# A change to a kernel

A Trainium2 kernel in raw Bass. Each change is traced through the code before it is run; then its result is given, and at the end why.

## The inputs

From the reference program:

~~~python
D_MODEL = 1024
BATCH = 1
SEQ = 1024
DEPTH = 1
DEC_BATCH = 8
DEC_SEQ = 16
PAST_LEN = 256
CHUNK = 64
N_HEADS_A = 16
HEAD_DIM = 64
D_ATT = N_HEADS_A * HEAD_DIM
D_RNN = D_MODEL
N_RNN_BLOCKS = 16
RNN_BLOCK = D_RNN // N_RNN_BLOCKS
CONV_WIDTH = 4
RGLRU_C = 8.0
N_GROUPS = 4
EXPERTS_PER_GROUP = 8
N_EXPERTS = N_GROUPS * EXPERTS_PER_GROUP
TOP_K = 2
D_EXPERT = 512
Q_BLOCK = 128
MOE_BLOCK = 128
FORGET_BIAS_INIT = 2.0
EPS = 1e-6
D_IN = 3 * D_ATT + N_HEADS_A + 2 * D_RNN
SPLITS = [D_ATT, 2 * D_ATT, 3 * D_ATT, 3 * D_ATT + N_HEADS_A, 3 * D_ATT + N_HEADS_A + D_RNN]
kernel_name = 'fox_rglru_hmoe_stream_step'
~~~

The reference program's inputs, by name, type and shape:

~~~text
x_prompt: float32 [1, 1024, 1024]
x_sample: float32 [8, 16, 1024]
cache_k: float32 [1, 8, 256, 16, 64]
cache_v: float32 [1, 8, 256, 16, 64]
cache_logf: float32 [1, 8, 256, 16]
state_conv: float32 [1, 8, 3, 1024]
state_h: float32 [1, 8, 1024]
c_prompt: float32 [1, 1024]
c_sample: float32 [8, 1024]
w_mod: float32 [1, 1024, 6144]
b_mod: float32 [1, 6144]
norm1: float32 [1, 1024]
w_in: float32 [1, 1024, 5136]
b_f: float32 [1, 16]
conv_w: float32 [1, 4, 1024]
conv_b: float32 [1, 1024]
w_r: float32 [1, 16, 64, 64]
b_r: float32 [1, 1024]
w_i: float32 [1, 16, 64, 64]
b_i: float32 [1, 1024]
rglru_lambda: float32 [1, 1024]
w_gate: float32 [1, 1024, 2048]
b_gate: float32 [1, 2048]
w_pa: float32 [1, 1024, 1024]
w_pb: float32 [1, 1024, 1024]
w_out: float32 [1, 1024, 1024]
norm2: float32 [1, 1024]
w_rg: float32 [1, 1024, 4]
b_rg: float32 [1, 4]
w_re: float32 [1, 1024, 32]
b_re: float32 [1, 32]
w1: float32 [1, 32, 1024, 512]
w3: float32 [1, 32, 1024, 512]
w2: float32 [1, 32, 512, 1024]
norm_f: float32 [1024]
~~~

## The kernel

This version passes the check below. Parts that the changes do not touch are left out, as marked.

~~~python
from contextlib import ExitStack
import concourse.bass as bass
from concourse import mybir
from concourse.alu_op_type import AluOpType as ALU
F32 = mybir.dt.float32
I32 = mybir.dt.int32
U32 = mybir.dt.uint32
F32R = mybir.dt.float32r
ACT = mybir.ActivationFunctionType
AX_X = mybir.AxisListType.X
P = 128
D = 1024
CH = D // P
SEQ = 1024
DB, DS = 8, 16
SMP = DB * DS
TOK = SEQ + SMP
NT = TOK // P
PT_ = SEQ // P
PAST = 256
LK = PAST + DS
H, HD = 16, 64
NC_ = DB + 1
G3 = 3
NG = TOK // G3
# ... lines 26 to 35 left out
R_CW, R_CB, R_BR, R_BI, R_LAM, R_BG, R_H0, R_CV = 0, 4, 5, 6, 7, 8, 10, 18
NR = 42
class Steps:
    def __init__(self, eng, sem):
        self.eng, self.sem, self.base, self.n = eng, sem, 0, 0
# ... lines 41 to 47 left out
def trunk(nc, a, o):
    (y_p, y_s, k_p, v_p, lf_p, cv_p, h_p, k_s, v_s, lf_s, cv_s, h_s) = o
    with ExitStack() as ctx:
        sems = {}
        def sem(name):
            if name not in sems:
                sems[name] = nc.alloc_semaphore(name=name)
            return sems[name]
# ... lines 56 to 70 left out
        WR = sb("weights", [P, 8192])
        def view(region, off, *dims):
            n = 1
            for d in dims:
                n *= d
            assert off + n <= region.shape[1], (off, n)
            v = region[:, off:off + n]
            if len(dims) == 2:
                v = v.rearrange("p (x y) -> p x y", x=dims[0])
            if len(dims) == 3:
                v = v.rearrange("p (x y z) -> p x y z", x=dims[0], y=dims[1])
            return v
# ... lines 83 to 99 left out
        causal16 = sb("causal16", [P, DS])
        cT = sb("cT", [P, CH, 32])
        pT = sb("pT", [P, CH, NR])
# ... lines 103 to 109 left out
        F_d = dram("F_d", [H, SEQ])
# ... lines 111 to 115 left out
        PS = ctx.enter_context(nc.psum_tensor("PS", [P, 8, 512], F32))
# ... lines 117 to 122 left out
        def tcols(t):
            return bass.ds(SEQ, P) if t is None else bass.ds(t * P, P)
        def mix_tile(at):
            return mix_d.rearrange("(c p) t -> p c t", p=P)[:, :, bass.ds(at, P)]
# ... lines 127 to 130 left out
        def mod_load(e, dst, piece, name):
            cols = bass.ds(piece * D, D)
            e.dma_start(dst[0], cut(spread(mod_d[0:1, cols]), dst[0])).then_inc(sem(name), 16)
            for b in range(DB):
                e.dma_start(dst[1][b * DS:(b + 1) * DS], cut(spread(mod_d[b + 1:b + 2, cols], DS), dst[1])).then_inc(sem(name), 16)
        MOD_LOAD = 16 * NC_
        hc = sb("hc", [P, CH, 36])
# ... lines 138 to 143 left out
        columns_ = hc[:].rearrange("p c n -> p (c n)")
# ... lines 145 to 153 left out
        TOKENS = ((0, 512), (512, 768), (768, SEQ))
        h_order = [(0, 0), (1, 0), (0, 1), (1, 1)] + [(c, g) for c in range(2, CH) for g in range(2)] + [(c, 2) for c in range(CH)]
        h_place = {what: k for k, what in enumerate(h_order)}
# ... lines 157 to 161 left out
        wv = [view(R, 0, CH, 512) for R in (WR, R4)]
        wvh = [part(f"wv_hi{j}", n, 4096, CH, 512) for j, n in enumerate(("weights", "region4"))]
        wvl = [part(f"wv_lo{j}", n, 0, CH, 512) for j, n in enumerate(("weights", "region4"))]
# ... lines 165 to 170 left out
        Fs = view(WR, 2048 + 2 * TOK, DB, LK)[0:H]
        lfT = sb("lfT", [P, NT, H])
        clf = sb("clf", [P, DB, 2, H])
        wq, wk = view(WR, 0, CH, P), view(WR, 1024, CH, P)
        wqh, wkh = part("wq_hi", "weights", 2048 + 4 * TOK, CH, P), part("wk_hi", "mixtmp", (2 + NT) * P, CH, P)
        wql, wkl = part("wq_lo", "weights", 0, CH, P), part("wk_lo", "weights", 1024, CH, P)
        ob = [view(WR, 3072 + 4 * TOK + 2 * P * s, 2 * P) for s in range(2)]
        qb, kb = ([view(WR, 2048 + TOK * (2 * j + k), TOK) for j in range(2)] for k in range(2))
# ... lines 179 to 185 left out
        cache_at = [view(WR, 2048 * j, 2, D) for j in range(4)]
# ... lines 187 to 194 left out
        def cache_in(e, n, rows_, name):
            v, r = cache_at[n], rows_.rearrange("(t p) h d -> p t (h d)", p=P)
            for k in range(2):
                half = r[:, k, :] if len(v.shape) == 3 else r[:, k, :].rearrange("p (x n) -> p x n", x=v.shape[2])
                e.dma_start(v[:, k], half).then_inc(sem(name), 16)
        kcT = [view(R4, CH * LK * j, CH, LK) for j in range(2)]
        v16 = [view(R4, 2 * CH * LK + D * j, D)[0:DS, :] for j in range(2)]
# ... lines 202 to 205 left out
        oas = view(mixtmp, 2048, CH, SMP)
        osb = [view(mixtmp, 1536 + 2 * P * j, 2, P) for j in range(2)]
        XW = 3 + SEQ + DB * (DS + 3)
        wx = [view(WR, 2048 * k, CH, P) for k in range(2)]
        wxh = [part(f"wx_hi{k}", "weights", 2048 * k + 1024, CH, P) for k in range(2)]
        wxl = [part(f"wx_lo{k}", "weights", 2048 * k, CH, P) for k in range(2)]
# ... lines 212 to 217 stand in the diff
        gel = [view(R4, 2368 + TOK * (2 + j), TOK) for j in range(2)]
        hb = view(R4, 2368 + 4 * TOK, TOK)
        hrow = qTs[:].rearrange("p c n -> p (c n)")[0:36, :]
        t8 = sb("t8", [P, DB])
        sp8 = sb("sp8", [P, CH])
        kT_lo = nc.alloc_sbuf_tensor_at("kT_lo", [P, D], F32R, offset=at["kTs"])[:, :].rearrange("p (c n) -> p c n", c=CH)
        wm = [view(WR, 2048 * s, CH, P) for s in range(4)] + [kTs]
        wmh = [part(f"wm_hi{s}", "weights", 2048 * s + 1024, CH, P) for s in range(4)] + [part("wm_hi4", "region4", 2368 + 2 * TOK, CH, P)]
# ... lines 226 to 232 left out
        LEAD = 3
        XS = G3 * CH
# ... lines 235 to 241 left out
        mix_slot = [first_slots[k] if k < 2 * LEAD else {"ob": 2 * (x in (XS - 3, XS - 1)), "oa": 1 + 2 * (x in (XS - 3, XS - 1)), "gate": 2 + q}[kind] for k, (kind, x, q) in enumerate(mix_order)]
        mix_turn = [mix_slot[:k].count(mix_slot[k]) for k in range(len(mix_order))]
        mix_place = {what: k for k, what in enumerate(mix_order)}
        wo_first = {k: 2 * n for n, k in enumerate(k for k, what in enumerate(mix_order) if what[0] != "gate" and what[1] in (XS - 5, XS - 4))}
        mt_first = {k: n for n, k in enumerate(k for k, what in enumerate(mix_order) if what[1] == XS - 2 and what[0] != "gate")}
        def panel_bank(k):
            kind, x, q = mix_order[k]
            return (2 + 2 * (x % 2) + q) if kind == "gate" else (0, 6)[x % 2] + q
        def panel_used(k):
            return sem(f"wm_mm{mix_slot[k]}"), mix_turn[k] + 1
# ... lines 252 to 263 left out
        h2 = [view(WR, D * j, D) for j in range(2)]
        h2T = [columns(obT, 768 + P * j) for j in range(2)]
        junk, N2 = view(WR, 2 * D, D), view(WR, 3 * D, D)
# ... lines 267 to 325 left out
        ewl = [part(f"ew_lo{u}", n, UNIT * k, 4, 512) for u, (n, _, k) in enumerate(raw_at)]
        ewh = [part(f"ew_hi{u}", n, UNIT * k, 4, 512) for u, (n, k) in enumerate(hi_at)]
        xg = [view(WR, D * j, D) for j in range(2)]
        xTh, xTl = part("xT_hi", "weights", D * 2, CH, P), part("xT_lo", "weights", D * 3, CH, P)
        yo = [view(WR, D * (4 + j), D) for j in range(2)]
        hs, hh_ = view(WR, D * 6, DE), view(WR, D * 6 + DE, DE)
# ... lines 332 to 346 left out
        y01 = [[view(R, D * t, D) for t in range(PT_)] + [view(WR, D * k, D)] for k, R in enumerate((R1, R2))]
# ... lines 348 to 359 left out
        copy, tt, ts, stt = nc.vector.tensor_copy, nc.vector.tensor_tensor, nc.vector.tensor_scalar, nc.vector.scalar_tensor_tensor
        act, mm, tr = nc.scalar.activation, nc.tensor.matmul, nc.tensor.transpose
# ... lines 362 to 375 left out
        with nc.Block() as block:
            @block.sync
            def _(e):
# ... lines 379 to 396 left out
                for r, nm in ((R_CB, "conv_b"), (R_BR, "b_r"), (R_BI, "b_i"), (R_LAM, "rglru_lambda")):
                    e.dma_start(prow[r:r + 1, :], a[nm]).then_inc(sem("p_in"), 16)
# ... lines 399 to 427 left out
                for hh in range(P // DS):
                    e.dma_start(causal16[hh * DS:(hh + 1) * DS, :], causal[0:DS, 0:DS]).then_inc(sem("c16_in"), 16)
# ... lines 430 to 444 left out
                e.wait_ge(sem("q0_mm"), G3)
                e.dma_start(wq, w_in[:, :, W_Q + P:W_Q + 2 * P]).then_inc(sem("wq_in"), 16)
                e.wait_ge(sem("k0_mm"), G3)
                e.dma_start(wk, w_in[:, :, W_K + P:W_K + 2 * P]).then_inc(sem("wk_in"), 16)
                e.wait_ge(sem("c16_in"), 16 * (P // DS))
# ... lines 450 to 483 left out
            def _(e):
# ... lines 485 to 487 left out
                act(csig, crow, ACT.Sigmoid).then_inc(sem("c_sig"), 1)
                def rms_tile(t):
# ... lines 490 to 494 left out
                    act(rms1[:, t:t + 1], ssq1[:, t:t + 1], ACT.Sqrt, scale=1.0 / D, bias=eps).then_inc(sem("rms"), 1)
# ... lines 496 to 498 left out
                def put_h(k):
                    c, g = h_order[k]
                    cols = slice(*TOKENS[g])
# ... lines 502 to 504 left out
                    act(hTh[:, c, cols], xT[:, c, cols], ACT.Identity, scale=A1[:, c, 0:1], bias=B1[:, c, 0:1]).then_inc(sem("h_hi"), 1)
# ... lines 506 to 540 left out
                act(hTh[:, :, SEQ:TOK], h_samp.rearrange("p (c n) -> p c n", c=CH), ACT.Copy).then_inc(sem("h_hi"), 1)
# ... lines 542 to 549 left out
                for n in range(G3):
                    e.wait_ge(sem("f_mm"), n + 1)
                    act(fa[:, n * NG:(n + 1) * NG], PS[LO_AT:LO_AT + H, 4 + n, 0:NG], ACT.Copy).then_inc(sem("f_low"), 1)
                e.wait_ge(sem("pT"), 1)
                act(t8[:], pT[:, :, R_LAM], ACT.Abs).then_inc(sem("sp"), 1)
# ... lines 555 to 561 left out
                act(t8[:], t8[:], ACT.Ln, bias=ones[:, 0:1]).then_inc(sem("sp"), 1)
                e.wait_ge(sem("fa"), 2)
                act(fa, fa, ACT.Ln, bias=ones[0:H, 0:1]).then_inc(sem("fa"), 1)
# ... lines 565 to 574 left out
                for n in range(G3):
# ... lines 576 to 580 left out
            def _(e):
# ... lines 582 to 585 left out
                copy(cT[:, :, 0:NC_], PS[:, 6, 0:CH * NC_].rearrange("p (c r) -> p c r", c=CH)).then_inc(sem("cT"), 1)
                copy(col[:, 0:2 * CH], PS[:, 6, CH * NC_:CH * NC_ + 2 * CH]).then_inc(sem("col"), 1)
# ... lines 588 to 594 left out
                def put_x(t):
                    e.wait_ge(sem("xn_T"), t + 1)
                    copy(xT[:, :, t * P:(t + 1) * P], banks(turn_bank[t], 2).rearrange("p (c n) -> p c n", c=CH)).then_inc(sem("xc_D"), 1)
                def put_sums(m):
                    e.wait_ge(sem("mod_mm"), m + 1)
                    copy(mpart[m % 2], PS[:, 7, :]).then_inc(sem("mod_ev"), 1)
# ... lines 601 to 607 left out
                def put_h(k):
                    c, g = h_order[k]
                    cols = slice(*TOKENS[g])
# ... lines 611 to 616 left out
                    ts(full, xT[:, c, cols], A1[:, c, 0:1], B1[:, c, 0:1], ALU.mult, ALU.add).then_inc(sem("h_f"), 1)
                    e.wait_ge(sem("h_f"), k + 1)
                    e.wait_ge(sem("h_hi"), k + 1)
                    lo_of(nc.vector, hTl[:, c, cols], full, hTh[:, c, cols]).then_inc(sem("h_lo"), 1)
# ... lines 621 to 623 left out
                def put_v(q):
                    n, t = divmod(q, NT)
                    e.wait_ge(sem("v_mm"), q + 1)
                    copy(vtok[:, t, 512 * n:512 * (n + 1)], PS[:, v_bank(q), :]).then_inc(sem("v_evD"), 1)
# ... lines 628 to 663 left out
                by_batch = lambda v: v[:, :, 1:].unsqueeze(3).broadcast_to([P, CH, DB, DS])
# ... lines 665 to 670 left out
                lo_of(nc.vector, hTl[:, :, SEQ:TOK], h_samp.rearrange("p (c n) -> p c n", c=CH), hTh[:, :, SEQ:TOK]).then_inc(sem("h_lo"), 1)
# ... lines 672 to 677 left out
                copy(pT[:].rearrange("p c r -> p (c r)"), PS[:, 7, 0:CH * NR]).then_inc(sem("pT"), 1)
                for n in range(G3):
                    cols = slice(n * NG, (n + 1) * NG)
                    e.wait_ge(sem("f_low"), n + 1)
                    stt(out=fz[:, cols], in0=PS[0:H, 4 + n, 0:NG], scalar=bf[:, 0:1], in1=fa[:, cols], op0=ALU.add, op1=ALU.add).then_inc(sem("fz"), 1)
# ... lines 683 to 690 left out
                copy(lfT[:].rearrange("p t h -> p (t h)"), PS[:, 7, CH * NR:CH * NR + NT * H]).then_inc(sem("lfT"), 1)
                e.wait_ge(sem("lf"), 1)
                e.wait_ge(sem("onesw"), 1)
                nc.vector.tensor_tensor_scan(Fp, onesw, lf[:, 0:SEQ], 0.0, ALU.mult, ALU.add).then_inc(sem("Fp"), 1)
                e.wait_ge(sem("sp"), 3)
                ts(sp4, pT[:, :, R_LAM], -1.0, 0.0, ALU.mult, ALU.max).then_inc(sem("spd"), 1)
# ... lines 697 to 708 left out
                copy(Fs[:, :, PAST:LK], lf[:, SEQ:TOK].rearrange("p (b t) -> p b t", b=DB)).then_inc(sem("Fs_new"), 1)
# ... lines 710 to 714 left out
                for n in range(G3):
                    e.wait_ge(sem("k0_mm"), n + 1)
                    copy(kb[0][:, n * NG:(n + 1) * NG], PS[:, n, 0:NG]).then_inc(sem("k0_ev"), 1)
            @block.tensor
            def _(e):
# ... lines 720 to 758 left out
                def v_chunk(c, t, n=0):
                    cols = slice(t * P, (t + 1) * P)
                    out = PS[:, v_bank(n * NT + t), :]
                    mm(out, hTh[:, c, cols], wvl[n][:, c, :], start=c == 0, stop=False)
                    mm(out, hTl[:, c, cols], wvh[n][:, c, :], start=False, stop=False)
                    last = mm(out, hTh[:, c, cols], wvh[n][:, c, :], start=False, stop=c == CH - 1)
# ... lines 765 to 818 left out
                for n in range(G3):
                    cols = slice(n * NG, (n + 1) * NG)
                    for c in range(CH):
                        mm(PS[:, 4 + n, 0:NG], wfh[:, c, :], hTl[:, c, cols], start=c == 0, stop=False)
                        last = mm(PS[:, 4 + n, 0:NG], wfh[:, c, :], hTh[:, c, cols], start=False, stop=c == CH - 1)
                    last.then_inc(sem("f_mm"), 1)
                for q in range(NT, 2 * NT):
                    v_product(q)
                    if q == NT + 2:
                        e.wait_ge(sem("lf"), 1)
                        e.wait_ge(sem("pT"), 1)
# ... lines 830 to 841 left out
                for g in range(2 * G3):
                    keys, n = divmod(g, G3)
                    if n == 0:
                        e.wait_ge(sem("w0_lo"), keys + 1)
                    if g == G3:
# ... lines 847 to 849 left out
                    cols = slice(n * NG, (n + 1) * NG)
                    product3(PS[:, n if keys else 4 + n, 0:NG], lambda c: wh[:, c, :], lambda c: wl[:, c, :],
                             lambda c: hTh[:, c, cols], lambda c: hTl[:, c, cols]).then_inc(sem("k0_mm" if keys else "q0_mm"), 1)
# ... lines 853 to 873 left out
        off_p = {g: width(tiles(w)[0]) * n for w in range(NS) for n, g in enumerate(tiles(w))}
# ... lines 875 to 892 left out
        GROUPS = [(p, keys, n, n) for p in range(1, CH - 1) for keys in range(2) for n in range(G3)]
# ... lines 894 to 909 left out
        assert n_done == (CH - 1) * 2 * G3 * CH
# ... lines 911 to 920 left out
        mod_done = {u1 - 1: n for n, (_, u1, _, _) in enumerate(MOD_SETS)}
        with nc.Block() as block:
            @block.sync
            def _(e):
                def pair_weights(p, keys):
                    if p > 1:
                        e.wait_ge(sem("kg_mm" if keys else "qg_mm"), (p - 1) * G3)
# ... lines 928 to 946 left out
                def sample_sums(b):
                    e.dma_start(Bs[b % 2].rearrange("p g l -> p (g l)"),
                                Fs_d[b].rearrange("h g l -> h (g l)").unsqueeze(1).broadcast_to([H // 2, DS, 2 * LK])).then_inc(sem(f"sB_in{b % 2}"), 16)
# ... lines 950 to 957 left out
                def mod_weights(u):
# ... lines 959 to 961 left out
                    v = {14: vtok[:, 0:PT_, 512:768], 15: view(WR, 2048, 4, 512)}.get(u, mod_v[u % 2])
                    e.dma_start(v, w_mod[:, c, 2 * D * group:2 * D * (group + 1)].rearrange("p (q n) -> p q n", q=v.shape[1])).then_inc(sem(mod_in(u)[0]), 16)
                for p in range(CH):
# ... lines 965 to 1005 left out
                    if p == CH - 2:
# ... lines 1007 to 1010 left out
                        e.wait_ge(sem("kg_mm"), (CH - 1) * G3)
                        e.wait_ge(sem("qg_mm"), (CH - 1) * G3)
# ... lines 1013 to 1026 left out
                def panels(m):
                    for k, (s, off) in enumerate((("xb_mm", W_X), ("gb_mm", W_G))):
                        if m is not None:
                            e.wait_ge(sem(s), m * 3)
                        e.dma_start(wx[k], w_in[:, :, bass.ds((0 if m is None else m) * P + off, P)]).then_inc(sem(f"wx_in{k}"), 16)
                def blocks(i, j):
                    e.wait_ge(sem(f"ri_done{j}"), i)
                    for k, nm in enumerate(("w_r", "w_i")):
                        e.dma_start(bw[j][:, HALVES[k]], a[nm][0, bass.ds((i * 2 + j) * 2, 2)].rearrange("a c d -> (a c) d")).then_inc(sem(f"bw_in{j}"), 16)
# ... lines 1036 to 1038 left out
                e.wait_ge(sem("so_A"), DB)
                e.wait_ge(sem("so_D"), DB)
                e.dma_start(oa_d.rearrange("(c p) t -> p c t", p=P)[:, :, SEQ:TOK], oas).then_inc(sem("oas_st"), 16)
                with e.Fori(0, CH // 2 - 1) as i:
                    for j in range(2):
                        blocks(i, j)
# ... lines 1045 to 1051 stand in the diff
                    if mix_turn[k]:
                        e.wait_ge(sem(f"wm_mm{mix_slot[k]}"), mix_turn[k])
                    elif mix_slot[k] < 2:
                        e.wait_ge(sem(("xb_mm", "gb_mm")[mix_slot[k]]), CH * 3)
                    elif mix_slot[k] == 4:
                        e.wait_ge(sem("qbd"), 3 * DB)
                    else:
                        e.wait_ge(sem("scan"), CH)
                        e.wait_ge(sem("ri_done1"), CH // 2)
                    w, off = {"gate": (w_gate, D * q), "oa": (w_pa, 0), "ob": (w_pb, 0)}[kind]
                    e.dma_start(wm[mix_slot[k]], w[:, :, x % CH * P + off:(x % CH + 1) * P + off]).then_inc(sem(f"wm_in{mix_slot[k]}"), 16)
# ... lines 1063 to 1107 left out
            def _(e):
# ... lines 1109 to 1111 left out
                def sample_part(p, keys):
                    if p:
                        e.wait_ge(sem("k_ev" if keys else "q_ev"), (p - 1) * G3 + (1 if p == CH - 1 and not keys else G3))
                    e.tensor_copy((kTs if keys else qTs)[:, p, :], (kb if keys else qb)[p % 2][:, SEQ:TOK]).then_inc(sem("qs_cp"), 1)
# ... lines 1116 to 1129 left out
                for b in range(DB):
                    j, cols = b % 2, slice(b * DS, (b + 1) * DS)
# ... lines 1132 to 1135 left out
                    e.tensor_copy(qbd[j][0:HD, :, 0:DS], qTs[0:HD, :, cols]).then_inc(sem("qbd"), 1)
                    e.tensor_copy(qbd[j][HD:P, :, DS:2 * DS], qTs[HD:P, :, cols]).then_inc(sem("qbd"), 1)
# ... lines 1138 to 1141 left out
                    e.tensor_copy(kcT[j][:, :, PAST:LK], kTs[:, :, cols]).then_inc(sem("qbd"), 1)
                def split_x(k, m):
                    e.wait_ge(sem(f"wx_hi{k}"), m + 1)
                    lo_of(e, wxl[k], wx[k], wxh[k]).then_inc(sem(f"wx_lo{k}"), 1)
                for k in range(2):
                    split_x(k, 0)
                e.wait_ge(sem("so_A"), DB)
# ... lines 1149 to 1154 stand in the diff
                    e.tensor_copy(xbs[j][:, :, 0:3], pT[:, bass.ds(m, 1), R_CV:NR].rearrange("p a (b k) -> p (a b) k", b=DB)).then_inc(sem(f"xpad{j}"), 1)
                    e.wait_ge(sem(f"xb_ev{j}"), i * 4 + 4)
                    e.wait_ge(sem(f"xpad{j}"), i + 1)
                    e.tensor_copy(hc[:, bass.ds(m, 1), 9:12], xbuf[j][:, SEQ:SEQ + 3].rearrange("p (a n) -> p a n", a=1)).then_inc(sem(f"tails{j}"), 1)
                    e.wait_ge(sem(f"tails{j}"), i * 2 + 1)
                    e.tensor_copy(hc[:, bass.ds(m, 1), 12:36].rearrange("p a (b k) -> p (a b) k", b=DB), xbs[j][:, :, DS:DS + 3]).then_inc(sem(f"tails{j}"), 1)
# ... lines 1161 to 1167 left out
                        split_x(k, i * 2 + 2)
                    pads(i + 1, 0)
                    for k in range(2):
                        split_x(k, i * 2 + 3)
                pads(CH // 2 - 1, 1)
                def split_m(k):
# ... lines 1174 to 1182 stand in the diff
                    e.wait_ge(sem(f"mixd{j}"), n * CH // 2 + i + 1)
                    e.tensor_tensor(tm[j][0], tm[j][0], tm[j][1], ALU.add).then_inc(sem(f"mixa{j}"), 1)
                    e.reg_mov(count, n * CH // 2 + i + 1)
                    e.wait_ge(sem("hrow"), 1)
                    e.wait_ge(sem(f"mixa{j}"), count)
                    e.dma_start(mix_d[bass.ds(i * 256 + j * P, P), n * NG:(n + 1) * NG], tm[j][0]).then_inc(sem(f"mix_st{j}"), 16)
                for n in range(G3):
                    with e.Fori(0, CH // 2 - (n == G3 - 1)) as i:
                        for j in range(2):
                            row_sum(n, i, j)
                row_sum(G3 - 1, CH // 2 - 1, 0)
            @block.scalar
            def _(e):
# ... lines 1196 to 1199 left out
                def put_q(p, n, turn):
                    e.wait_ge(sem("qg_mm"), (p - 1) * G3 + turn + 1)
# ... lines 1202 to 1208 left out
                def exps(g, hh):
                    u, row = 2 * (g % PT_) + hh, probs_of(g, hh)
                    e.wait_ge(sem(f"ttr{hh}"), g + 1)
                    act(row, row, ACT.Exp, scale=-1.0, bias=mn[:, u:u + 1], accum_out=ls[:, u:u + 1]).then_inc(sem(f"exp{hh}"), 1)
# ... lines 1213 to 1265 left out
                def exps(b, g):
                    q = 2 * (b % 2) + g
                    e.wait_ge(sem("s_ttr"), 2 * b + g + 1)
                    act(sS[b % 2][:, g, :], sS[b % 2][:, g, :], ACT.Exp, scale=-1.0, bias=mn[:, q:q + 1], accum_out=ls[:, q:q + 1]).then_inc(sem("s_exp"), 1)
# ... lines 1270 to 1275 left out
                def put_o(b):
                    e.wait_ge(sem("ot2_mm"), b + 1)
                    act(oas[0:HD, :, b * DS:(b + 1) * DS], PS[0:HD, 7, 256:512].rearrange("p (c n) -> p c n", c=CH)[:, :, 0:DS], ACT.Copy).then_inc(sem("so_A"), 1)
                def sample_sums(b):
                    e.wait_ge(sem("s_ttr"), 2 * b - 2)
                    e.dma_start(Bs[b % 2].rearrange("p g l -> p (g l)"),
                                Fs_d[b].rearrange("h g l -> h (g l)").unsqueeze(1).broadcast_to([H // 2, DS, 2 * LK])).then_inc(sem(f"sB_in{b % 2}"), 16)
# ... lines 1283 to 1315 left out
                def gates(i, j, after_sigmoids):
                    m = i * 2 + j
                    e.wait_ge(sem("scan"), m)
                    for n in range(G3):
                        b = (6, 0, 6)[n]
                        e.reg_mov(count, m * 2 + n + 1 if n < 2 else i + 1)
                        e.wait_ge(sem("bw_zero2"), 2)
                        e.wait_ge(sem("ri_mm" if n < 2 else f"ri_done{j}"), count)
                        cols = slice(n * NG, (n + 1) * NG)
                        for half, to in enumerate(HALVES):
                            act(rr[to, cols], PS[HALVES[0], b + half, 0:NG], ACT.Sigmoid, bias=pT[to, bass.ds(m, 1), R_BR]).then_inc(sem("sig"), 1)
                            act(ii[to, cols], PS[HALVES[1], b + half, 0:NG], ACT.Sigmoid, bias=pT[to, bass.ds(m, 1), R_BI]).then_inc(sem("sig"), 1)
                    after_sigmoids()
                    e.reg_mov(count, m * 12 + 12)
                    e.wait_ge(sem("bw_zero2"), 2)
                    e.wait_ge(sem("sig"), count)
                    act(Rr, rr, ACT.Exp, scale=sp8[:, bass.ds(m, 1)]).then_inc(sem("decay"), 1)
                    e.reg_mov(count, m + 1)
                    e.wait_ge(sem("bw_zero2"), 2)
                    e.wait_ge(sem("decay"), count)
                    act(rr, rr, ACT.Tanh, scale=sp4[:, bass.ds(m, 1)]).then_inc(sem("tanh"), 1)
                    e.wait_ge(sem("tanh"), m + 1)
                    act(rr, rr, ACT.Sqrt).then_inc(sem("root"), 1)
                def split_m(k):
                    e.wait_ge(sem(f"wm_in{mix_slot[k]}"), mix_turn[k] * 16 + 16)
                    act(wmh[mix_slot[k]], wm[mix_slot[k]], ACT.Copy).then_inc(sem(f"wm_hi{mix_slot[k]}"), 1)
                def step(new, old, more=True):
                    if new:
# ... lines 1344 to 1347 left out
                        for n in range(G3):
# ... lines 1349 to 1351 left out
                            else:
                                act(xbuf[j][:, 3 + n * NG:3 + SEQ], PS[:, n, 0:SEQ - n * NG], ACT.Copy).then_inc(sem(f"xb_ev{j}"), 1)
                                act(xbs[j][:, :, 3:3 + DS], PS[:, n, SEQ - n * NG:NG].rearrange("p (b t) -> p b t", b=DB), ACT.Copy).then_inc(sem(f"xb_ev{j}"), 1)
                    def next_weights():
                        if new and more:
                            split_x(0, m + 1)
                        elif new:
                            split_m(0)
                    if old:
                        gates(*old, next_weights)
                    else:
                        next_weights()
                    if new:
                        e.wait_ge(sem(f"y_made{j}"), i)
                        for n in range(G3):
# ... lines 1367 to 1376 left out
                def put_gate(k):
# ... lines 1378 to 1380 left out
                        e.wait_ge(sem(f"mixd{x % 2}"), x // 2 - 1)
                    act(sg[x % 4][q], PS[:, panel_bank(k), 0:NG], ACT.Sigmoid, bias=pT[:, x % CH, R_BG + q:R_BG + q + 1]).then_inc(sem("sg"), 1)
                def last_gates(n):
                    b = (6, 0, 6)[n]
                    if n < 2:
                        e.wait_ge(sem("ri_mm"), 2 * (CH - 1) + n + 1)
# ... lines 1387 to 1395 stand in the diff
                        e.wait_ge(sem("wm_mm4"), 2)
                    for c in range(0, CH, 2):
                        act(oah[:, c:c + 2, :], oa[:, c:c + 2, :], ACT.Copy).then_inc(sem("oa_hi"), 1)
                def split_ob(n):
                    if n:
                        e.wait_ge(*panel_used(mix_place["ob", n * CH - 1, 1]))
                    else:
# ... lines 1403 to 1425 stand in the diff
                act(hrow, banks(6, 2, 36), ACT.Copy).then_inc(sem("hrow"), 1)
                e.wait_ge(sem("hrow"), 1)
                e.dma_start(h_p[0], hrow[0:1, :]).then_inc(sem("hc_out"), 16)
                e.dma_start(h_s[0], hrow[1:9, :]).then_inc(sem("hc_out"), 16)
                e.dma_start(cv_p[0, 0], hrow[9:12, :]).then_inc(sem("hc_out"), 16)
                e.dma_start(cv_s[0].rearrange("b k d -> (b k) d"), hrow[12:36, :]).then_inc(sem("hc_out"), 16)
                split_m(7)
                put_gate(5)
                for k in range(2 * LEAD, len(mix_order)):
# ... lines 1435 to 1437 left out
                    if k + 2 < len(mix_order):
                        split_m(k + 2)
# ... lines 1440 to 1456 left out
            def _(e):
                count, count2 = e.alloc_register("count"), e.alloc_register("count2")
                def put_k(p, n, turn):
                    e.wait_ge(sem("kg_mm"), (p - 1) * G3 + turn + 1)
                    if p >= 2:
                        e.wait_ge(sem("qs_cp"), 2 * (p - 1))
                    copy(kb[p % 2][:, n * NG:(n + 1) * NG], PS[:, 7, 0:NG]).then_inc(sem("k_ev"), 1)
# ... lines 1464 to 1492 left out
                def put_keys_out(p, c):
# ... lines 1494 to 1496 left out
                    if c:
                        copy(kst[:, 8, :], PS[:, 4, 0:P]).then_inc(sem("ev0"), 1)
                    else:
                        copy(kst[:, 0:4, :], PS[:, 4, :].rearrange("p (t n) -> p t n", t=4)).then_inc(sem("ev0"), 1)
                def put_turned(w, c):
# ... lines 1502 to 1504 left out
                    copy(PTb[c][0][:, 0:m], PS[:, 4, 0:m]).then_inc(sem("ev0"), 1)
# ... lines 1506 to 1520 left out
                for w in range(NS):
# ... lines 1522 to 1524 left out
                    for n, g in enumerate(ahead):
# ... lines 1526 to 1555 left out
                def put_keys(b):
                    e.wait_ge(sem("kc_ps"), 2 * b + 2)
                    copy(kcT[b % 2][:, 4:8, 0:PAST], banks(2, 2).rearrange("p (c n) -> p c n", c=4)).then_inc(sem("kc_D"), 1)
                def mask_new(b):
                    e.wait_ge(sem(f"sB_in{b % 2}"), b // 2 * 16 + 16)
                    tt(Bs[b % 2][:, :, PAST:LK], Bs[b % 2][:, :, PAST:LK], causal16[:].rearrange("p (a n) -> p a n", a=1).broadcast_to([P, 2, DS]), ALU.add).then_inc(sem("s_mask"), 1)
# ... lines 1562 to 1567 left out
                def put_o(b):
                    e.wait_ge(sem("ot2_mm"), b + 1)
                    copy(oas[HD:P, :, b * DS:(b + 1) * DS], PS[HD:P, 7, 256:512].rearrange("p (c n) -> p c n", c=CH)[:, :, DS:2 * DS]).then_inc(sem("so_D"), 1)
# ... lines 1571 to 1599 left out
                def conv(i, j):
# ... lines 1601 to 1603 left out
                    par = lambda r: pT[:, bass.ds(m, 1), r]
                    xcs = xc[j][:, SEQ:TOK].rearrange("p (b t) -> p b t", b=DB)
                    for k in range(4):
                        if k:
                            st.wait()
                        for dst, src in ((xc[j][:, 0:SEQ], xbuf[j][:, k:k + SEQ]), (xcs, xbs[j][:, :, k:k + DS])):
# ... lines 1610 to 1616 left out
                def recur(i, j):
                    m = i * 2 + j
                    e.wait_ge(sem("decay"), m + 1)
                    st.did(tt(ii, ii, xc[j], ALU.mult))
                    st.wait()
                    st.did(stt(out=ii, in0=Rr, scalar=1.0, in1=ii, op0=ALU.add, op1=ALU.mult))
                    e.wait_ge(sem("root"), m + 1)
                    st.wait()
                    st.did(tt(ii, ii, rr, ALU.mult))
                    st.wait()
                    a0 = Rr[:, SEQ:TOK].rearrange("p (b t) -> p b t", b=DB)[:, :, 0]
                    b0 = ii[:, SEQ:TOK].rearrange("p (b t) -> p b t", b=DB)[:, :, 0]
                    st.did(tt(t8[:], a0, pT[:, bass.ds(m, 1), R_H0:R_H0 + DB].rearrange("p a b -> p (a b)"), ALU.mult))
                    st.wait()
                    st.did(tt(b0, b0, t8[:], ALU.add))
                    st.did(nc.vector.memset(a0, 0.0))
                    st.wait()
# ... lines 1634 to 1644 stand in the diff
                with e.Fori(0, CH // 2 - 1) as i:
                    st.base, st.n = i * PER + CONV, 0
                    conv(i, 1)
                    recur(i, 0)
                    conv(i + 1, 0)
                    recur(i, 1)
# ... lines 1651 to 1653 left out
                def split_m(k):
                    e.wait_ge(sem(f"wm_hi{mix_slot[k]}"), mix_turn[k] + 1)
                    lo_of(nc.vector, wml[mix_slot[k]], wm[mix_slot[k]], wmh[mix_slot[k]]).then_inc(sem(f"wm_lo{mix_slot[k]}"), 1)
                def gated(k):
# ... lines 1658 to 1668 left out
                    tt(tm[j][q], PS[:, panel_bank(k), 0:NG], sg[x % 4][q], ALU.mult).then_inc(sem("mixp" if q else f"mixd{j}"), 1)
# ... lines 1670 to 1673 left out
                def split_ob(n):
                    cols = slice(n * NG, (n + 1) * NG)
                    for c in range(0, CH, 2):
                        e.wait_ge(sem("ob_hi"), n * 4 + c // 2 + 1)
                        lo_of(nc.vector, obl[:, c:c + 2, cols], obT[:, c:c + 2, cols], obh[:, c:c + 2, :]).then_inc(sem("ob_lo"), 1)
                e.wait_ge(sem("y_made0"), CH // 2)
                for k in (1, 2):
                    e.wait_ge(sem(f"wm_in{mix_slot[k]}"), mix_turn[k] * 16 + 16)
                    copy(wmh[mix_slot[k]], wm[mix_slot[k]]).then_inc(sem(f"wm_hi{mix_slot[k]}"), 1)
                    split_m(k)
                recur(CH // 2 - 1, 1)
                split_ob(0)
                split_m(6)
                split_m(7)
                for k in range(2 * LEAD, len(mix_order)):
# ... lines 1689 to 1691 left out
                    if k + 2 < len(mix_order):
                        split_m(k + 2)
# ... lines 1694 to 1708 left out
            def _(e):
                def scores(w):
                    p, s = pair_of(w)
                    j, first = p % 2, tiles(w)[0]
                    if s == 4 and p == CH - 1:
                        e.wait_ge(sem("q_ev"), p * G3)
                    if s == 0 and p:
                        e.wait_ge(sem("q_ev"), p * G3 - (p == CH - 1))
                        e.wait_ge(sem("k_ev"), p * G3)
# ... lines 1718 to 1748 left out
                def values(w):
                    p = pair_of(w)[0]
                    for c, (g, b0, b1) in enumerate(parts(w)):
# ... lines 1752 to 1762 left out
                def project(first, n):
                    for k in range(first, first + n):
                        group, c = divmod(k, CH)
                        p, keys, q, turn = GROUPS[group]
                        if c == 0:
                            if turn == 0:
                                e.wait_ge(sem("qk_lo"), p * 2 + keys - 1)
                            if group:
                                p0, keys0, _, turn0 = GROUPS[group - 1]
                                e.wait_ge(sem("k_ev" if keys0 else "q_ev"), (p0 - 1) * G3 + turn0 + 1)
                        wl, wh = (wkl, wkh) if keys else (wql, wqh)
                        cols = slice(q * NG, (q + 1) * NG)
                        mm(PS[:, 7, 0:NG], wh[:, c, :], hTl[:, c, cols], start=c == 0, stop=False)
                        mm(PS[:, 7, 0:NG], wl[:, c, :], hTh[:, c, cols], start=False, stop=False)
                        last = mm(PS[:, 7, 0:NG], wh[:, c, :], hTh[:, c, cols], start=False, stop=c == CH - 1)
# ... lines 1778 to 1780 left out
                def modulate(w, where):
                    for u in mod_at.get((w, where), ()):
                        u0, u1, bank, _ = next(x for x in MOD_SETS if u < x[1])
                        if u == u0 and bank == 7:
                            e.wait_ge(sem("q_ev"), (CH - 1) * G3)
# ... lines 1786 to 1788 left out
                        for q in range(4):
                            out, w_ = PS[32 * q:32 * q + 32, bank, :], {15: view(WR, 2048, 4, 512)}.get(u, mod_v[u % 2])[:, q, :]
# ... lines 1791 to 1843 left out
                def turn_sample_probs(b, g):
# ... lines 1845 to 1849 left out
                    tr(PS[0:DS, 6, 2 * P:3 * P], sS[b % 2][:, g, PAST:LK], ident[:]).then_inc(sem("s_tp"), 1)
                def sample_products(b):
# ... lines 1852 to 1856 left out
                    for g in range(2):
# ... lines 1858 to 1862 left out
                        for q in range(4):
                            c, qs = 4 * g + q, slice(q * 32, q * 32 + 32)
                            last = mm(PS[qs, 7, g * P:(g + 1) * P], PTs[b % 2][0:DS, g, 2, qs], v16[b % 2][:, c * P:(c + 1) * P], start=False, stop=True)
# ... lines 1866 to 1885 left out
                def gates(i, j, n):
                    m = i * 2 + j
                    b = (6, 0, 6)[n]
                    if n == 0:
                        e.wait_ge(sem(f"conv{j}"), i + 1)
                        e.wait_ge(sem(f"bw_in{j}"), i * 32 + 32)
                    if n != 1:
                        e.wait_ge(sem("sig"), m * 12 + 2 * n)
# ... lines 1894 to 1899 stand in the diff
                        m = i * 2 + j
                    def project(k, n):
                        cols = slice(n * NG, (n + 1) * NG)
                        product3(PS[:, 3 * k + n, 0:NG], lambda c: wxh[k][:, c, :], lambda c: wxl[k][:, c, :],
                                 lambda c: hTh[:, c, cols], lambda c: hTl[:, c, cols]).then_inc(sem(("xb_mm", "gb_mm")[k]), 1)
                    if new:
                        e.wait_ge(sem("wx_lo0"), m + 1)
                        e.wait_ge(sem(f"xb_ev{1 - j}"), (i + j) * 4)
                        if old:
                            e.wait_ge(sem("sig"), (m - 1) * 12)
                        for n in range(G3):
                            project(0, n)
                    if old:
                        gates(*old, 0)
                        if new:
                            e.wait_ge(sem(f"xb_ev{j}"), i * 4 + 2)
                        gates(*old, 1)
# ... lines 1917 to 1920 left out
                    if old:
                        gates(*old, 2)
# ... lines 1923 to 1931 left out
                step((CH // 2 - 1, 1), (CH // 2 - 1, 0))
                def panel(k):
                    kind, x, q = mix_order[k]
                    n = x // CH
                    e.wait_ge(sem(f"wm_lo{mix_slot[k]}"), mix_turn[k] + 1)
                    if kind == "gate" and x >= 2:
# ... lines 1938 to 1950 stand in the diff
                    cols = slice(n * NG, (n + 1) * NG)
# ... lines 1952 to 1961 stand in the diff
                for jj in range(2):
                    e.wait_ge(sem(f"tails{jj}"), CH)
                for c in range(CH):
                    last = tr(PS[0:36, 6 + c // 4, (c % 4) * P:(c % 4 + 1) * P], hc[:, c, :], ident[:])
                last.then_inc(sem("hc_ps"), 1)
                for k in range(2 * LEAD - 1, len(mix_order)):
# ... lines 1968 to 1972 left out
        with nc.Block() as block:
            @block.sync
            def _(e):
                def rows_in(j, at):
                    e.dma_start(xo[j], cut(xp[bass.ds(at, P), :], xo[j])).then_inc(sem(f"xo_in{j}"), 16)
# ... lines 1978 to 1980 left out
                for t in range(2, NT):
                    j, n = t % 2, t // 2
                    e.wait_ge(sem(f"out_mm{j}"), n)
                    if t == 2 * NG // P:
                        e.wait_ge(sem("mix_st0"), G3 * CH // 2 * 16)
# ... lines 1986 to 2006 left out
                for b in range(DB):
                    e.dma_start(G2[1][b * DS:(b + 1) * DS], spread(mod_d[b + 1:b + 2, bass.ds(5 * D, D)], DS)).then_inc(sem("g2_in"), 16)
                e.wait_ge(sem("h2_made0"), PT_ // 2 + 2)
                load_units(slice(0, 1), 0, (2, 3))
                e.dma_start(G2[0], spread(mod_d[0:1, bass.ds(5 * D, D)])).then_inc(sem("g2_in"), 16)
# ... lines 2012 to 2020 left out
                with e.Fori(0, MORE) as i:
                    with e.If(i < more):
                        ex_id = e.value_load(meta[0:1, bass.ds(i, 1)], min_val=0, max_val=NE - 1)
                        load_units(bass.ds(ex_id, 1), i + NE, range(NU))
# ... lines 2025 to 2030 left out
                for t in range(NT):
                    e.wait_ge(sem("o_made"), t + 1)
                    to = y_s.rearrange("b t d -> (b t) d") if t == PT_ else y_p[0, t * P:(t + 1) * P, :]
                    e.dma_start(to, out_t[t % RING]).then_inc(sem(f"o_out{t % RING}"), 16)
# ... lines 2035 to 2037 left out
            def _(e):
# ... lines 2039 to 2060 left out
                def gather(s):
                    e.indirect_dma_start(out=xg[s % 2], out_offset=None, in_=h2_d, in_offset=bass.IndirectOffsetOnAxis(ap=rows[:, s:s + 1], axis=0),
                                         bounds_check=TOK - 1, oob_is_err=False).then_inc(sem(f"xg_in{s % 2}"), 16)
                def scatter(s):
                    e.wait_ge(sem("yo_A"), 2 * s + 2)
                    e.indirect_dma_start(out=y2_d, out_offset=bass.IndirectOffsetOnAxis(ap=dest[:, s:s + 1], axis=0), in_=yo[s % 2], in_offset=None,
# ... lines 2067 to 2083 left out
                with e.Fori(0, MORE) as i:
                    with e.If(i < more):
# ... lines 2086 to 2089 left out
                        e.indirect_dma_start(out=xg[0], out_offset=None, in_=h2_d, in_offset=bass.IndirectOffsetOnAxis(ap=gidx[:], axis=0),
# ... lines 2091 to 2094 left out
                        e.indirect_dma_start(out=y2_d, out_offset=bass.IndirectOffsetOnAxis(ap=didx[:], axis=0), in_=yo[0], in_offset=None,
# ... lines 2096 to 2104 left out
            def _(e):
# ... lines 2106 to 2111 left out
                def rms2(t):
# ... lines 2113 to 2118 left out
                    act(rms[:, j:j + 1], ssq[:, j:j + 1], ACT.Sqrt, scale=1.0 / D, bias=eps).then_inc(sem(f"rms2{j}"), 1)
# ... lines 2120 to 2149 left out
                act(rms[:, 0:1], ssq[:, 0:1], ACT.Sqrt, scale=1.0 / D, bias=bias_b).then_inc(sem("rms20"), 1)
# ... lines 2151 to 2242 left out
                def root(t):
                    j = t % RING
                    e.wait_ge(sem("ss3"), t + 1)
                    act(rms3s[:, j:j + 1], ssq3[:, j:j + 1], ACT.Sqrt, scale=1.0 / D, bias=eps).then_inc(sem("rms3"), 1)
# ... lines 2247 to 2256 left out
            def _(e):
# ... lines 2258 to 2299 left out
                def turned(t):
# ... lines 2301 to 2304 left out
                    copy(h2T[j][:, 0:4, :], PS[:, 4, :].rearrange("p (c n) -> p c n", c=4)).then_inc(sem(f"ht_D{j}"), 1)
# ... lines 2306 to 2315 left out
                def choose(t):
# ... lines 2317 to 2323 left out
                    step(copy(gif[:, j:j + 1], gi[:, j, 0:1]))
# ... lines 2325 to 2329 left out
                    step(copy(eid[:, j, :], ei[:, j, 0:2]))
# ... lines 2331 to 2345 left out
                    else:
                        copy(Mrun[:, 1, :], M[:, 0, :]).then_inc(sem("Mrun"), 1)
# ... lines 2348 to 2412 left out
                def block_experts():
# ... lines 2414 to 2418 left out
                    copy(meta[0:1, MORE:], endb[0:1, NE - 1:NE]).then_inc(sem("meta"), 1)
# ... lines 2420 to 2441 left out
                def last_y():
# ... lines 2443 to 2445 left out
                    copy(yo[(NE - 1) % 2][:, 512:], PS[:, 6, :]).then_inc(sem("yo_A"), 1)
# ... lines 2447 to 2530 left out
            def _(e):
# ... lines 2532 to 2534 left out
                def half(j, k, first=False, chunks=range(CH)):
# ... lines 2536 to 2591 left out
                for t in range(2, LAST):
# ... lines 2593 to 2599 left out
                    half(j, 1).then_inc(sem(f"out_mm{j}"), 1)
# ... lines 2601 to 2604 left out
                half(0, 0).then_inc(sem("out_h0"), 1)
# ... lines 2606 to 2609 left out
                half(0, 1, chunks=range(6, CH)).then_inc(sem("out_mm0"), 1)
# ... lines 2611 to 2734 left out
~~~

## The check

Each version is built for the chip and then run in the instruction-level simulator with its race detector on. The run must end, and the outputs must be finite and agree with the reference within bounds. A version can fail by a data race, a semaphore race, a deadlock, NaN or inf, wrong values, a read of memory that it has not written, or a refusal by the build. The simulator fills memory that was never written with NaN and refuses most reads of bytes that still belong to an earlier tile.

## Change 1, to the kernel above

~~~diff
--- before.py
+++ after.py
@@ -212,6 +212,8 @@
         rr, ii, Rr = (view(WR, 4096 + TOK * k, TOK) for k in range(3))
         bw = [view(WR, 4096 + 3 * TOK + P * j, P) for j in range(2)]
         HALVES = (slice(0, HD), slice(HD, P))
+        bw_end = view(WR, 4096 + 3 * TOK + 2 * P, 2, P)
+        SIGS = 12 * (CH - 1) + 6
         xbuf = [view(R4, 1184 * j, XW) for j in range(2)]
         xbs = [xbuf[j][:, 3 + SEQ:].rearrange("p (b t) -> p b t", b=DB) for j in range(2)]
         xc = [view(R4, 2368 + TOK * j, TOK) for j in range(2)]
@@ -1045,7 +1047,10 @@
                         panels(i * 2 + j + 1)
                 blocks(CH // 2 - 1, 0)
                 panels(CH - 1)
-                blocks(CH // 2 - 1, 1)
+                e.wait_ge(sem("bw_zero"), 1)
+                for k, nm in enumerate(("w_r", "w_i")):
+                    for half, to in enumerate(HALVES):
+                        e.dma_start(bw_end[to, k, to], a[nm][0, 2 * CH - 2 + half:2 * CH - 1 + half].rearrange("a c d -> (a c) d")).then_inc(sem("bw_in_end"), 16)
                 e.wait_ge(sem("oas_st"), 16)
                 def panel_in(k):
                     kind, x, q = mix_order[k]
@@ -1149,6 +1154,7 @@
                 e.wait_ge(sem("so_D"), DB)
                 for j in range(2):
                     e.memset(xbuf[j][:, 0:3], 0.0).then_inc(sem("bw_zero2"), 1)
+                e.memset(bw_end, 0.0).then_inc(sem("bw_zero"), 1)
                 def pads(i, j):
                     m = i * 2 + j
                     e.wait_ge(sem(f"conv{j}"), i)
@@ -1174,9 +1180,9 @@
                     e.wait_ge(sem(f"wm_hi{mix_slot[k]}"), mix_turn[k] + 1)
                     lo_of(e, wml[mix_slot[k]], wm[mix_slot[k]], wmh[mix_slot[k]]).then_inc(sem(f"wm_lo{mix_slot[k]}"), 1)
                 split_m(0)
-                e.wait_ge(sem(f"wm_in{mix_slot[3]}"), mix_turn[3] * 16 + 16)
-                e.tensor_copy(wmh[mix_slot[3]], wm[mix_slot[3]]).then_inc(sem(f"wm_hi{mix_slot[3]}"), 1)
                 for k in (3, 4, 5):
+                    e.wait_ge(sem(f"wm_in{mix_slot[k]}"), mix_turn[k] * 16 + 16)
+                    e.tensor_copy(wmh[mix_slot[k]], wm[mix_slot[k]]).then_inc(sem(f"wm_hi{mix_slot[k]}"), 1)
                     split_m(k)
                 count = e.alloc_register("count")
                 def row_sum(n, i, j):
@@ -1387,9 +1393,8 @@
                     else:
                         e.wait_ge(sem("ri_done1"), CH // 2)
                     cols = slice(n * NG, (n + 1) * NG)
-                    for half, to in enumerate(HALVES):
-                        act(rr[to, cols], PS[HALVES[0], b + half, 0:NG], ACT.Sigmoid, bias=pT[to, CH - 1, R_BR:R_BR + 1]).then_inc(sem("sig"), 1)
-                        act(ii[to, cols], PS[HALVES[1], b + half, 0:NG], ACT.Sigmoid, bias=pT[to, CH - 1, R_BI:R_BI + 1]).then_inc(sem("sig"), 1)
+                    act(rr[:, cols], PS[:, b, 0:NG], ACT.Sigmoid, bias=pT[:, CH - 1, R_BR:R_BR + 1]).then_inc(sem("sig"), 1)
+                    act(ii[:, cols], PS[:, b + 1, 0:NG], ACT.Sigmoid, bias=pT[:, CH - 1, R_BI:R_BI + 1]).then_inc(sem("sig"), 1)
                 def split_oa(n):
                     e.wait_ge(sem("oa_in"), n * 16 + 16)
                     if n == 0:
@@ -1403,23 +1408,23 @@
                         for j in range(2):
                             e.wait_ge(sem(f"y_made{j}"), CH // 2)
                     for c in range(0, CH, 2):
+                        if n == 0 and c == 2:
+                            e.wait_ge(sem("h_cp"), 2 * CH)
                         act(obh[:, c:c + 2, :], obT[:, c:c + 2, n * NG:(n + 1) * NG], ACT.Copy).then_inc(sem("ob_hi"), 1)
                 e.wait_ge(sem("scan"), CH - 1)
                 for n in range(G3):
                     last_gates(n)
-                e.wait_ge(sem("sig"), 12 * CH)
+                e.wait_ge(sem("sig"), SIGS)
                 act(Rr, rr, ACT.Exp, scale=sp8[:, CH - 1:CH]).then_inc(sem("decay"), 1)
                 e.wait_ge(sem("decay"), CH)
                 act(rr, rr, ACT.Tanh, scale=sp4[:, CH - 1:CH]).then_inc(sem("tanh"), 1)
                 e.wait_ge(sem("tanh"), CH)
                 act(rr, rr, ACT.Sqrt).then_inc(sem("root"), 1)
-                split_m(4)
                 for k in range(3):
                     put_gate(k)
-                split_m(5)
                 split_ob(0)
+                split_m(6)
                 put_gate(3)
-                split_m(6)
                 put_gate(4)
                 e.wait_ge(sem("oas_st"), 16)
                 e.wait_ge(sem("hc_ps"), 1)
@@ -1634,11 +1639,12 @@
                     e.wait_ge(sem("h_cp"), m * 2)
                     nc.vector.tensor_tensor_scan(hb, Rr, ii, 0.0, ALU.mult, ALU.add).then_inc(sem("scan"), 1)
                     e.wait_ge(sem("scan"), m + 1)
-                    copy(hc[:, bass.ds(m, 1), 0:1], hb[:, SEQ - 1:SEQ].rearrange("p (a n) -> p a n", a=1)).then_inc(sem("h_cp"), 1)
-                    copy(hc[:, bass.ds(m, 1), 1:9], hb[:, SEQ:TOK].rearrange("p (a b t) -> p a b t", a=1, b=DB)[:, :, :, DS - 1]).then_inc(sem("h_cp"), 1)
                     e.wait_ge(sem(f"gb_ev{j}"), i * 3 + 3)
                     e.wait_ge(sem("scan"), m + 1)
                     tt(obT[:, bass.ds(m, 1), :], hb.rearrange("p (a n) -> p a n", a=1), gel[j].rearrange("p (a n) -> p a n", a=1), ALU.mult).then_inc(sem(f"y_made{j}"), 1)
+                    e.wait_ge(sem("scan"), m + 1)
+                    copy(hc[:, bass.ds(m, 1), 0:1], hb[:, SEQ - 1:SEQ].rearrange("p (a n) -> p a n", a=1)).then_inc(sem("h_cp"), 1)
+                    copy(hc[:, bass.ds(m, 1), 1:9], hb[:, SEQ:TOK].rearrange("p (a b t) -> p a b t", a=1, b=DB)[:, :, :, DS - 1]).then_inc(sem("h_cp"), 1)
                 RECUR = 6
                 PER = 2 * (CONV + RECUR)
                 conv(0, 0)
@@ -1894,6 +1900,16 @@
                     for half, rows_ in enumerate(HALVES):
                         last = mm(PS[:, b + half, 0:NG], bw[j][rows_, :], xc[j][rows_, n * NG:(n + 1) * NG], start=True, stop=True)
                     last.then_inc(sem(f"ri_done{j}") if n == G3 - 1 else sem("ri_mm"), 1)
+                def end_gates(n):
+                    b = (6, 0, 6)[n]
+                    if n == 0:
+                        e.wait_ge(sem("conv1"), CH // 2)
+                        e.wait_ge(sem("bw_in_end"), 64)
+                    if n != 1:
+                        e.wait_ge(sem("sig"), 12 * (CH - 1) + n)
+                    for k in range(2):
+                        last = mm(PS[:, b + k, 0:NG], bw_end[:, k, :], xc[1][:, n * NG:(n + 1) * NG], start=True, stop=True)
+                    last.then_inc(sem("ri_done1" if n == G3 - 1 else "ri_mm"), 1)
                 def step(new, old):
                     if new:
                         i, j = new
@@ -1938,13 +1954,14 @@
                         e.wait_ge(sem("sg"), 2 * (x - 2) + q + 1)
                     elif kind == "gate":
                         e.wait_ge(sem("xb_ev1"), 4 * (CH // 2))
-                        e.wait_ge(sem("gb_ev1"), G3 * (CH // 2))
+                        if panel_bank(k) > 2:
+                            e.wait_ge(sem("gb_ev1"), G3 * (CH // 2 - 1) + panel_bank(k) - 2)
                     elif x >= 2:
                         e.wait_ge(sem("mixp"), x - 1) if q else e.wait_ge(sem(f"mixd{x % 2}"), x // 2)
                     elif x:
                         e.wait_ge(sem("hrow"), 1)
                     else:
-                        e.wait_ge(sem("sig"), 12 * CH)
+                        e.wait_ge(sem("sig"), SIGS)
                     def ready(c):
                         if kind != "gate" and c % 2 == 0:
                             e.wait_ge(sem(kind + "_lo"), n * 4 + c // 2 + 1)
@@ -1952,10 +1969,10 @@
                     xh, xl = {"gate": (hTh[:, :, cols], hTl[:, :, cols]), "oa": (oah, oal), "ob": (obh, obl[:, :, cols])}[kind]
                     product3(PS[:, panel_bank(k), 0:NG], lambda c: wmh[mix_slot[k]][:, c, :], lambda c: wml[mix_slot[k]][:, c, :],
                              lambda c: xh[:, c, :], lambda c: xl[:, c, :], ready).then_inc(panel_used(k)[0], 1)
-                gates(CH // 2 - 1, 1, 0)
-                gates(CH // 2 - 1, 1, 1)
+                end_gates(0)
+                end_gates(1)
                 panel(0)
-                gates(CH // 2 - 1, 1, 2)
+                end_gates(2)
                 for k in range(1, 2 * LEAD - 1):
                     panel(k)
                 e.wait_ge(sem("h_cp"), 2 * CH)
~~~

### Trace

1. Hunks in order.
   - New view `bw_end` in WR and constant `SIGS`.
   - Sync: `blocks(CH // 2 - 1, 1)` becomes a wait on `bw_zero` plus four DMAs that increment `bw_in_end`.
   - GpSimd: memset of `bw_end`.
   - GpSimd: makes the hi parts for k = 3, 4, 5 instead of only k = 3.
   - ACT: `last_gates` uses two full-partition sigmoids instead of four half ones.
   - ACT: `split_ob` gains an `h_cp` wait, the `sig` target becomes `SIGS`, `split_m(4)` and `split_m(5)` go, `split_m(6)` moves earlier.
   - DVE `recur`: the `hc` copies move after the `obT` product.
   - PE: `end_gates` replaces the last `gates`; `panel` gets finer `gb_ev1` waits and `SIGS`.

2. Space and neighbours of `bw_end`. TOK = 1152, so the offset is 4096 + 3456 + 256 = 7808 and the end is 8064, inside 8192. `rr`, `ii`, `Rr` end at 7552 and `bw` covers 7552 to 7808, so there is no overlap. Earlier tenants in this Block are `cache_at[3]` (6144 to 8192) and `ob` (7680 to 8192). The memset follows GpSimd's waits `so_A >= DB` and `so_D >= DB`, which sit behind the last sample's products; the old `bw` loads lie over the same cache slot and wait for the same two. A later tenant is `wm_hi3` at 7168 to 8192. Slots 2 and 3 are loaded on first use only after `scan >= CH` and `ri_done1 >= CH // 2`. The last `ri_done1` comes from `end_gates(2)`, and matmuls complete in program order by the Trainium skill's TensorE page, so every read of `bw_end` is over.

3. Contents of `bw_end`. The memset increments `bw_zero`; sync waits for 1, then writes `bw_end[to, k, to]`, a 64 by 64 block, from block 14 or 15 of 16. The old call read two blocks from (3·2 + 1)·2 = 14, the same ones. Four DMAs give 64, and PE waits for 64, the full total, so no partial count can pass. The off-diagonal blocks stay zero. Column block k = 0 holds `w_r` and k = 1 holds `w_i`.

4. Is the product the same? Formerly bank b + half held r in partitions 0–63 and i in 64–127 for one block. Now bank b holds r for all 128 channels and bank b + 1 holds i. The sigmoids read `PS[:, b]` into `rr` with R_BR and `PS[:, b + 1]` into `ii` with R_BI. Operands are SBUF, K = 128, N = 384, one bank each: legal.

5. Counts on `sig`. Channels 0 to 6 give 84; the last gives 3·2 = 6, so 90 = `SIGS`. `end_gates(0)` waits for 84, `end_gates(2)` for 86, which is both reads of banks 6 and 7 from n = 0. `end_gates(1)` writes banks 0 and 1, whose previous readers are within the 84; the eviction of the last xb product precedes `conv1 >= 4`. `ri_mm` reaches 15 and 16, matching `2 * (CH - 1) + n + 1`; `ri_done1` reaches 4. The printed waits for 96 are all replaced; whether an omitted line waits for 96 cannot be seen.

6. The removed `blocks` call took with it `ri_done1 >= 3`, which protected `bw[1]` from overwrite. Nothing overwrites `bw[1]` until slot 3. `bw_in1` now ends at 96, and `gates(i, 1)` runs only for i = 0, 1, 2, needing 96 at most.

7. Finer bank waits. The last gb products are in banks 3, 4, 5, and their evictions bring `gb_ev1` to 10, 11, 12. The formula gives 3·3 + bank − 2 = 10, 11, 12. Bank 2 held xb part 2, whose two evictions are inside `xb_ev1 >= 16`. Could panel 0 in bank 2 collide with ACT reading banks 3 to 5? Those are different banks. ACT is strict FIFO, so count 10 cannot come from a later eviction.

8. GpSimd hi parts. Each k waits for `wm_in` at `mix_turn[k] * 16 + 16`, copies, increments `wm_hi`, and `split_m` waits for it. On a reused slot the load waited for `wm_mm` of the earlier panel, so the overwrite of `wmh` follows its readers. On a first use of slot 2 or 3 the load waited for `scan` and `ri_done1`. Slot 4's hi part lies over `gel[0]`; the DVE wait `y_made0 >= CH // 2` before k = 1, 2 fits its first use there, though `first_slots` is not printed. GpSimd touches SBUF only. Each `wm_hi` increment occurs once per k; `split_m(4)` and `split_m(5)` are gone from ACT, so nothing is doubled.

9. Does the earlier `split_m(6)` on ACT lock anything? Its load needs at most panels 0 to 5 complete, or the last scan. Panels 4 and 5 need `sg` of 1 and 2, from `put_gate(0)` and `put_gate(1)`, already issued; panel 3 needs only `xb_ev1`, `gb_ev1` and `wm_lo`. Panel 5 stands behind the `hc` transposes, which need `h_cp` and `tails`, not `put_gate(3)`. GpSimd reaches k = 5 without ACT. No cycle appears in the printed lines.

10. Moved `hc` copies. They read `hb` after `y_made`. The next scan still waits `h_cp >= m * 2`, closing the overwrite of `hb`. `RECUR` counts only `st.did`, unchanged. The remaining question is who took `y_made` as proof that `hb` was free. `split_ob(0)` does: it writes `obh` after both `y_made` reach 4. The added `h_cp >= 2 * CH` stands before chunk c = 2 and so covers columns 768 onward of `obh`, but not its first 768. Whether those touch `hb` (region4 6976 to 8128) depends on the omitted `obh` placement, so the printed lines show no overlap. The copies that give `h_cp` need nothing from ACT, so the new wait ends.

11. The `hc` transposes wait for `h_cp >= 16`, behind the last scan, hence behind `root` and `sig` 90, so banks 6 and 7 are free by then. The first oa or ob panel in bank 0 waits for 90.

12. No fault follows from the printed lines. The riskiest new access is the first write to `obh` while the late copies still read `hb`; from chunk 2 on, `e.wait_ge(sem("h_cp"), 2 * CH)` closes it, and the first chunk rests on an unseen offset. The version is expected to pass.

Verdict before the run: it passes the check (chance of passing: 82 in 100).

### Result

The version passed the check. It also gave the right result on a Trainium2 chip.

## Why change 1 passed

A near version failed with a data race:

~~~text
RaceCondition: Single-core race (core 0)
WRITE(ob_hi_76) without proper synchronization with prior op READ(region4) which is DVE instruction #1084, but this WRITE is only synchronized with DVE instructions through #1083.
Prior Instruction I-6165 : DVE TensorCopy wait:S[scan]>=8 out=[dt.float32@hc_set+252:[[288, 128], [1, 1]]] in=[dt.float32@region4_set+7999:[[9216, 128], [1, 1]]]  update:S[h_cp]++1
Current Instruction I-3927 : ACT Activation out=[dt.float32r@ob_hi_76_set+1536:[[3072, 128], [1, 768]]] in=[dt.float32@region3_set+4608:[[9216, 128], [1152, 2], [1, 384]], 0, 1, 0] func=ActivationFunctionType.Copy  update:S[ob_hi]++1
~~~

From that version to this one:

~~~diff
--- before.py
+++ after.py
@@ -1409,4 +1409,6 @@
                             e.wait_ge(sem(f"y_made{j}"), CH // 2)
                     for c in range(0, CH, 2):
+                        if n == 0 and c == 2:
+                            e.wait_ge(sem("h_cp"), 2 * CH)
                         act(obh[:, c:c + 2, :], obT[:, c:c + 2, n * NG:(n + 1) * NG], ACT.Copy).then_inc(sem("ob_hi"), 1)
                 e.wait_ge(sem("scan"), CH - 1)
~~~

The riskiest edit is in `recur`: the two copies into `hc` now follow the `obT` product that increments `y_made`. They still read `hb`, which fills region4 columns 6976 to 8127. In the earlier kernel the copies preceded that product, so `y_made{j}` at `CH // 2`, awaited by `split_ob(0)`, also covered them. Now it does not.

The near version lacks only the added wait, and its message shows the result. The DVE copy reads region4 column 7999, which is 6976 + 1023, the `SEQ - 1` element. The ACT write at `ob_hi` +1536, from region3 +4608 (4 times 1152), is the c = 4 pair. It is ordered only through DVE #1083, while the copy is #1084; #1083 is likely the product.

Here `e.wait_ge(sem("h_cp"), 2 * CH)` at c = 2 waits for all 16 copies before that pair is written. The c = 0 write needs no wait: if `obh` lies wholly in region4, the 9216 and 3072 row lengths start it at 6144 or lower, so the pair ends by column 6912, below `hb`. ACT has already issued what the last scan needs, so the wait ends. The deciding rule, from the message and the code, is that a semaphore orders only what precedes its increment.

The trace in hindsight. The forecast was right. Step 10 decided it: it asked who took `y_made` as proof that `hb` was free, and found `split_ob(0)` and the line that closes it.

Step 10 is false in "The copies that give `h_cp` need nothing from ACT": they wait on `scan`, and `recur` waits on `decay` and `root` from ACT before that scan. Those ACT instructions are issued before `split_ob(0)`, so there is still no cycle. Step 9 is false in the same way in "GpSimd reaches k = 5 without ACT": GpSimd's own `split_m(0)`, ahead of that loop, waits for the `wm_hi` that ACT's `split_m(0)` gives. ACT issues that one in `step`, before `split_m(6)`, so it makes no cycle either.

Its open doubt, the first 768 columns of `obh`, is settled by the message's offsets and row lengths, if `obh` lies in region4: that pair ends by 6912, below 6976. Steps 8 and 9 rested on the left-out `mix_order` and `first_slots`; the pass found no race or hang there.

To carry over. When reads move behind the instruction whose semaphore others wait on, find every waiter that reuses the buffer those reads use, and check that it waits for the moved reads before its first overlapping write.
